# A change to a kernel

A Trainium2 kernel in Tile. Each change is traced through the code before it is run; then its result is given, and at the end why.

## The inputs

From the reference program:

~~~python
D_MODEL = 1024
BATCH = 1
SEQ = 512
DEPTH = 1
CTX_LEN = 256
GRID_W = 64
ATTN_HEADS = 8
ATTN_KV_HEADS = 2
ATTN_GROUP = ATTN_HEADS // ATTN_KV_HEADS
HEAD_DIM = 128
ROPE_AXIS_DIM = HEAD_DIM // 2
ROPE_THETA = 10000.0
Q_BLOCK = 128
GDN_HEADS = 8
GDN_DK = 128
GDN_DV = 128
GDN_CHUNK = 64
SHORT_CONV = 3
D_FF = 2816
FFN_CONV = 3
NORM_EPS = 1e-6
ATTN_Q_W = ATTN_HEADS * HEAD_DIM
ATTN_KV_W = ATTN_KV_HEADS * HEAD_DIM
GDN_QK_W = GDN_HEADS * GDN_DK
GDN_V_W = GDN_HEADS * GDN_DV
GDN_CONV_W = 2 * GDN_QK_W + GDN_V_W
IN_SPLITS = (ATTN_KV_W, ATTN_KV_W, GDN_CONV_W, 2 * GDN_HEADS, 2 * GDN_HEADS, ATTN_Q_W, GDN_V_W, 2 * D_MODEL)
CTX_COLS = 2 * ATTN_KV_W + GDN_CONV_W + 4 * GDN_HEADS
IN_COLS = CTX_COLS + ATTN_Q_W + GDN_V_W + 2 * D_MODEL
kernel_name = 'hybrid_gqa_gdn_convffn_prefix_block'
_drawn_inputs = setup_inputs
def setup_inputs(seed: int = 0) -> dict:
    key = jax.random.key(seed)
    ks = jax.random.split(key, 22)
    f32 = jnp.float32
    def dense(k, shape, fan_in, s=1.0):
        return s * (fan_in ** -0.5) * jax.random.normal(k, shape, f32)
    dt = jnp.exp(jax.random.uniform(ks[10], (DEPTH, 2, GDN_HEADS), f32,
                                    minval=math.log(1e-3), maxval=math.log(1e-1)))
    return {
        'x': jax.random.normal(ks[0], (BATCH, SEQ, D_MODEL), f32),
        'c': jax.random.normal(ks[1], (BATCH, D_MODEL), f32),
        'ctx': jax.random.normal(ks[2], (BATCH, CTX_LEN, D_MODEL), f32),
        'c_ctx': jax.random.normal(ks[3], (D_MODEL,), f32),
        'w_mod': dense(ks[4], (DEPTH, D_MODEL, 6 * D_MODEL), D_MODEL, 0.5),
        'b_mod': 0.02 * jax.random.normal(ks[5], (DEPTH, 6 * D_MODEL), f32),
        'w_in': dense(ks[6], (DEPTH, D_MODEL, IN_COLS), D_MODEL),
        'q_norm_w': 1.0 + 0.05 * jax.random.normal(ks[7], (DEPTH, HEAD_DIM), f32),
        'k_norm_w': 1.0 + 0.05 * jax.random.normal(ks[8], (DEPTH, HEAD_DIM), f32),
        'conv_qkv_w': dense(ks[9], (DEPTH, SHORT_CONV, GDN_CONV_W), SHORT_CONV),
        'a_log': jnp.log(jax.random.uniform(ks[11], (DEPTH, 2, GDN_HEADS), f32, minval=1.0, maxval=16.0)),
        'dt_bias': dt + jnp.log(-jnp.expm1(-dt)),
        'gdn_norm_w': 1.0 + 0.05 * jax.random.normal(ks[12], (DEPTH, GDN_DV), f32),
        'w_pa': dense(ks[13], (DEPTH, ATTN_Q_W, D_MODEL), ATTN_Q_W),
        'w_pd': dense(ks[14], (DEPTH, GDN_V_W, D_MODEL), GDN_V_W),
        'w_out': dense(ks[15], (DEPTH, D_MODEL, D_MODEL), D_MODEL),
        'w_up': dense(ks[16], (DEPTH, D_MODEL, 2 * D_FF), D_MODEL),
        'ffn_conv_w': dense(ks[17], (DEPTH, FFN_CONV, 2 * D_FF), FFN_CONV),
        'ffn_conv_b': 0.02 * jax.random.normal(ks[18], (DEPTH, 2 * D_FF), f32),
        'w_down': dense(ks[19], (DEPTH, D_FF, D_MODEL), D_FF),
        'final_norm_w': 1.0 + 0.05 * jax.random.normal(ks[20], (D_MODEL,), f32),
    }
def setup_inputs(seed=0):
    import zlib
    import numpy as np
    out = dict(_drawn_inputs(seed))
    spreads = {}
    factors = {'ctx': 5.821,
     'c_ctx': 3.131,
     'b_mod': 2.933,
     'q_norm_w': 8.0,
     'k_norm_w': 8.0,
     'gdn_norm_w': 8.0,
     'ffn_conv_b': 8.0}
    for name, (base, spread) in spreads.items():
        noise = np.random.default_rng([zlib.crc32(name.encode()), seed]).standard_normal(out[name].shape)
        drawn = base * np.exp(spread * noise) if base else spread * noise
        out[name] = jnp.asarray(drawn.astype(out[name].dtype))
    for name, factor in factors.items():
        out[name] = (out[name] * factor).astype(out[name].dtype)
    return out
~~~

## The kernel

This version passes the check below. Parts that the changes do not touch are left out, as marked.

~~~python
from contextlib import ExitStack
import concourse.bass as bass
import concourse.tile as tile
from concourse import mybir
F32 = mybir.dt.float32
F32R = mybir.dt.float32r
AF = mybir.ActivationFunctionType
ALU = mybir.AluOpType
AX = mybir.AxisListType
PSUM = bass.MemoryType.PSUM
DRAM = bass.MemoryType.DRAM
P = 128
D = 1024
KT = 8
NL = 512
NCX = 256
NA = NL + NCX
DFF = 2816
NFF = DFF // P
EPS = 1e-6
HD = 128
NH = 8
NP = 4
BIG = 1e30
NG, NX = 4, 1
NRM = "dve"
SOLVE = 2500000
POPS = (1, 3, 5, 7)
CHUNK, WK, W0, W1, RI, RS, RO = 1, 10, 76, 0, 3.0, 2.8, 2.0
RI0 = 2.4
NB = 6 - NX
# ... lines 32 to 45 stand in the diff
DAT = [(int(DA[i]), int(DA[i + 1])) for i in range(0, len(DA), 2)]
KPIN, LAG, FQ = 1, 3, 4
LPIN = 1
LORD = 'x0 x1 x2 w0 w1 h0 h1 w2 w3 w4 w5 w6 w7'
WB = 8
P0 = 1
GL = 4
UH = 3
OH = 3
D0, D1 = 4, 10
U0, U1 = 2, 5
RW = 10
AKP = 18
SPOOL = [int(c) for c in '123']
AP2 = 7
PIN = 1
RA = .6
F0, F1, F2, F3 = 3, 1, 1, 1
HCO, QO = 16, 16
AQ, AK, AM, AR = 24, 10, 32, 10
C_ID, C_ONE, C_MS, C_MI, C_TRI = 0, 128, 256, 512, 768
# ... lines 67 to 73 stand in the diff
    pinned = [False]
    class Ordered:
        def matmul(self, *a, **k):
            i = nc.tensor.matmul(*a, **k)
            return tc.keep_in_program_order(i) if pinned[0] else i
        def transpose(self, *a, **k):
            i = nc.tensor.transpose(*a, **k)
            return tc.keep_in_program_order(i) if pinned[0] else i
    T = Ordered()
    class Pairs(list):
        def __getitem__(self, i):
            if not isinstance(i, tuple):
                return list.__getitem__(self, i)
            return list.__getitem__(self, i[1] // 2)[:, i[1] % 2, i[2]]
    es = ExitStack()
    def dump(name, ap):
        if dbg is not None and name in dbg:
            SP.dma_start(dbg[name], ap)
# ... lines 92 to 98 left out
    def tt(out, a, b, op, eng=None):
        put((eng or V).tensor_tensor(out=out, in0=a, in1=b, op=op))
    def ts(out, a, s1, op0, s2=None, op1=None, eng=None):
        if op1 is None:
            (eng or V).tensor_scalar(out=out, in0=a, scalar1=s1, scalar2=None, op0=op0)
        else:
            (eng or V).tensor_scalar(out=out, in0=a, scalar1=s1, scalar2=s2, op0=op0, op1=op1)
    def stt(out, a, s, b, op0, op1):
        V.scalar_tensor_tensor(out=out, in0=a, scalar=s, in1=b, op0=op0, op1=op1)
    def act(out, a, f=AF.Copy, **kw):
        put(A.activation(out, a, f, **kw))
    def split(hi, lo, src):
        act(hi, src)
        tt(lo, src, hi, ALU.subtract)
    def mm3(ps, wh, wl, xh, xl, k, n):
        T.matmul(ps, wh, xh, start=(k == 0), stop=False)
        T.matmul(ps, wh, xl, start=False, stop=False)
        T.matmul(ps, wl, xh, start=False, stop=(k == n - 1))
    def mm(ps, a, b, start=True, stop=True):
        T.matmul(ps, a, b, start=start, stop=stop)
    with es:
        cp = es.enter_context(tc.tile_pool(name="cp", bufs=1))
        dp = es.enter_context(tc.tile_pool(name="dp", bufs=1, space=DRAM))
        ws = es.enter_context(tc.tile_pool(name="ws", bufs=2))
# ... lines 123 to 133 left out
        cr = es.enter_context(tc.tile_pool(name="cr", bufs=1, side="right"))
        cst = cr.tile([P, C_TRI], F32, name="cst")
        with sooner():
            SP.dma_start(cst[:, 0:C_MS], consts[:, 0:C_MS])
        ident = cst[:, C_ID:C_ID + 128]
        ones = cst[:, C_ONE:C_ONE + 128]
        msk_s = (cst[:, C_MS:C_MS + 128], cst[:, C_MS + 128:C_MS + 256])
        msk_i = (cst[:, C_MI:C_MI + 128], cst[:, C_MI + 128:C_MI + 256])
        cpad = cp.tile([P, S_END + 128], F32, name="col")
        col = cpad[:, 0:S_END]
        with sooner():
            SP.dma_start(col, cols)
        for o in (8, 32):
            ts(col[:, S_BMOD + o:S_BMOD + o + 8], col[:, S_BMOD + o:S_BMOD + o + 8], 1.0, ALU.add)
        mhalf = cp.tile([P, 32], F32, name="mhalf")
        V.memset(mhalf, -0.5)
        half6 = cpad[:, S_END:S_END + 6]
        G.memset(half6, 0.5)
        epss = {v: cpad[:, S_END + 6 + i:S_END + 7 + i] for i, v in enumerate((1.0, 4.0, 512.0))}
        for v, t in epss.items():
            G.memset(t, v * EPS)
        mod = cr.tile([P, 48], F32, name="mod")
        modc = cp.tile([P, 16], F32, name="modc")
        def rsqrt(out, a, s, eps):
            n = a.shape[1]
            ts(out, a, s, ALU.mult, eps, ALU.add)
            tt(out, out, mhalf[:, 0:n], ALU.pow, G)
# ... lines 161 to 163 left out
        def transpose(out, in_):
            T.transpose(out, in_, ident)
        def mbank():
            return mmp.tile([P, 512], F32, name="mb", tag="mm")
        def m2bank():
            return mmp2.tile([P, 512], F32, name="mc", tag="mc")
        def xbank():
            return xps.tile([P, 4, P], F32, name="xb", tag="x")
        flat = lambda t: t.rearrange("p a b -> p (a b)")
        def load_w(src, nk=KT, pool=None, bufs=OH, n=None):
            raw = ws.tile([P, 1024], F32, name="wraw", tag="wraw", bufs=2)
            hi = (pool or ws).tile([P, 1024], F32R, name="whi", tag="whi", bufs=bufs if pool else 3)
            lo = (pool or ws).tile([P, 1024], F32R, name="wlo", tag="wlo", bufs=bufs if pool else 3)
            n = n or nk * P
            with first() if pool is None else ExitStack():
                SP.dma_start(raw[:, 0:n], src)
                act(hi[:, 0:n], raw[:, 0:n])
                tt(lo[:, 0:n], raw[:, 0:n], hi[:, 0:n], ALU.subtract, G if pinned[0] and POOLW else V)
            return hi, lo
        def gemm(ps, w, xh, xl, k0=0, n=KT, tot=KT):
            hi, lo = w
            for k in range(n):
                ks = slice(k * P, k * P + P)
                mm3(ps, hi[:, ks], lo[:, ks], xh[:, k0 + k, :], xl[:, k0 + k, :], k0 + k, tot)
# ... lines 188 to 208 left out
        hxp = hx_es.enter_context(tc.tile_pool(name="hxp", bufs=1, side="right"))
        hxH = hxp.tile([P, KT, NL], F32R, name="hxH")
        hxL = Pairs()
        hx_pair = lambda dt: hxp.tile([P, 2, NL], dt, name="hxL", tag="hxL", bufs=KT // 2)
        st_es = ExitStack()
        stp = st_es.enter_context(tc.tile_pool(name="stp", bufs=1, side="right", reuse_waits="tile"))
        hc_es = ExitStack()
        hcp = hc_es.enter_context(tc.tile_pool(name="hcp", bufs=1, side="right"))
        hcH = hcp.tile([P, KT, NCX], F32R, name="hcH")
        hcL = Pairs()
        hc_pair = lambda dt: hcp.tile([P, 2, NCX], dt, name="hcL", tag="hcL", bufs=KT // 2)
        def cbuf():
            return stp.tile([P, NA], F32, name="co", tag="co", bufs=3)
        def gemm_steps(ps, w, xh, xl, n=KT, k0=0, tot=KT):
            hi, lo = w
# ... lines 224 to 242 left out
        def conv_proj(tile_idx, out, with_ctx):
# ... lines 244 to 246 left out
            t1 = stp.tile([P, NA], F32, name="t1", tag="t1", bufs=2)
# ... lines 248 to 254 left out
        def tokens(h, part, src):
# ... lines 256 to 260 left out
            def piece(c0, m):
                pb = xbank()
                for i in range(m):
                    transpose(pb[:, i, :], src[:, (c0 + i) * P:(c0 + i + 1) * P])
                with first():
                    if part == 1:
                        act(o[:, c0 * P:(c0 + m) * P], flat(pb)[:, 0:m * P])
                    if part != 2:
                        for i in range(m):
                            act(pb[:, i, :], pb[:, i, :], AF.Square, accum_out=kss[:, c0 + i:c0 + i + 1])
                    if part == 2:
                        for i in range(c0, c0 + m):
                            act(o[:, i * P:(i + 1) * P], pb[:, i - c0, :], AF.Copy, scale=hks[h][:, i:i + 1])
            def finish():
                with first():
                    if part != 0:
                        SP.dma_start((None, ktd, vtd)[part][h], o)
                    if part != 2:
                        rr, q = (rkq, rkk)[part][h], (128.0, 1.0)[part]
                        act(rr, kss[:, 0:n], AF.Identity, scale=q, bias=epss[4 * q])
                        tt(rr, rr, mhalf[:, 0:n], ALU.pow, G)
                    if part == 1:
                        act(hks[h], kss[:, 0:n], AF.Identity, scale=0.25, bias=epss[1.0])
                        tt(hks[h], hks[h], half6, ALU.pow, G)
# ... lines 285 to 290 left out
        def defer(fn, age):
            late.append((tick[0] + age, fn))
# ... lines 293 to 300 left out
        def head_out(h, part, o):
            if part != 2:
                SP.dma_start((qTd, kTd)[part][h], o[:, 0:(NL if part == 0 else NA)])
            defer(lambda: tokens(h, part, o), (AQ, age[0], age[0])[part])
        def z_proj(h):
            ps = mbank()
            yield from gemm_steps(ps, load_w(w_cm[24 + h]), hxH, hxL)
            with first():
                tz = stp.tile([P, 512], F32, name="tz", tag="t1", bufs=2)
                act(tz, ps, AF.Tanh, scale=0.5)
                o = cbuf()
                stt(o[:, 0:NL], tz, 1.0, ps, ALU.add, ALU.mult)
                SP.dma_start(szd[h], o[:, 0:NL])
        def gate_proj(c, pool=None):
            ps = mbank()
            yield from gemm_steps(ps, load_w(w_cm[32 + c]), hxH, hxL)
            with first():
                o = pool.tile([P, NL], F32, name="go", tag="gt", bufs=2) if pool else cbuf()
                act(o[:, 0:NL], ps, AF.Tanh, scale=0.5)
                SP.dma_start(tdr[c], o[:, 0:NL])
        def late_mods():
            cw = lmp[0].tile([P, D], F32, name="cw")
            ms = lmp[0].tile([P, 32], F32, name="ms")
            def row():
                return lmp[0].tile([P, D], F32, name="wl", tag="wl", bufs=2)
            SP.dma_start(cw, rows[R_C:R_END].partition_broadcast(P))
            th = row()
            act(th, cw, AF.Tanh, scale=0.5)
            stt(cw, th, 1.0, cw, ALU.add, ALU.mult)
            yield
            for j in range(24):
                wl = row()
                SP.dma_start(wl, w_mod2[j])
                tc.keep_in_program_order(V.scalar_tensor_tensor(out=wl, in0=wl, scalar=0.5, in1=cw, op0=ALU.mult, op1=ALU.mult,
                                                                accum_out=ms[:, j:j + 1]))
                if j % 8 == 7:
                    tt(mod[:, 9 + j:17 + j], ms[:, j - 7:j + 1], col[:, S_BMOD + 9 + j:S_BMOD + 17 + j], ALU.add)
                yield
        def gate_mods(pool, fs):
            two_rows = lambda: fs.tile([P, 2, D], F32, name="wl2", tag="ot")
            cw = pool.tile([P, D], F32, name="cw2")
            ms = pool.tile([P, 8], F32, name="ms2")
            SP.dma_start(cw, rows[R_C:R_END].partition_broadcast(P))
            th = two_rows()
            act(th[:, 0], cw, AF.Tanh, scale=0.5)
            stt(cw, th[:, 0], 1.0, cw, ALU.add, ALU.mult)
            yield
            for j in range(0, 8, 2):
                wl = two_rows()
                SP.dma_start(wl, w_mod2[24 + j:26 + j].rearrange("j p d -> p j d"))
                yield
                for i in range(2):
                    tc.keep_in_program_order(V.scalar_tensor_tensor(out=wl[:, i], in0=wl[:, i], scalar=0.5, in1=cw, op0=ALU.mult,
                                                                    op1=ALU.mult, accum_out=ms[:, j + i:j + i + 1]))
                yield
            tt(mod[:, 40:48], ms, col[:, S_BMOD + 40:S_BMOD + 48], ALU.add)
# ... lines 357 to 362 left out
        order = [(h + i % 2, part) for h in range(0, NH, 2) for i, part in enumerate((1, 1, 2, 2))]
# ... lines 364 to 371 left out
        with m1_es:
            m1 = m1_es.enter_context(tc.tile_pool(name="m1", bufs=1))
            mps = m1_es.enter_context(tc.tile_pool(name="mps", bufs=NB, space=PSUM))
            xs = []
            wms = []
            def ordered_load(out, in_):
                i = SP.dma_start(out, in_)
                if LPIN:
                    tc.keep_in_program_order(i)
            hw = []
            for op in LORD.split():
                i = int(op[1])
                with sooner():
                    if op[0] == "w":
                        wms.append(m1.tile([P, 4, 512], F32, name="wm", tag="in", bufs=WB))
                        ordered_load(wms[i], w_mod1[i // 2, i % 2])
                    elif op[0] == "h":
                        h, part = order[i]
# ... lines 390 to 406 stand in the diff
            cs32 = m1.tile([P, KT, 32], F32, name="cs32")
            G.memset(cs32, 0.0)
# ... lines 409 to 425 stand in the diff
                if k0 == 0:
                    mpm[nb] = mps.tile([P, 512], F32, name="pm", tag="pm", bufs=PMB)
                ps = mpm[nb]
                for k in range(k0, k1):
                    q = slice(32 * (k % 4), 32 * (k % 4) + 32)
                    mm(ps[q], cs32[:, k, :], wms[2 * nb + k // 4][:, k % 4, :], k < 4, k >= 4)
                if k1 == KT:
                    mrows[nb] = m1.tile([P, 512], F32, name="mrow", tag="mrow", bufs=2)
                    act(mrows[nb], ps)
            def mod_cols(nb, mrow):
                pst = xbank()[:, 0, 0:8].rearrange("p (a b) -> p a b", b=2)
                for i in range(4):
                    mm(pst[:, i, :], mrow[:, i * P:(i + 1) * P], sel)
                ks = slice(2 * nb, 2 * nb + 2)
# ... lines 440 to 489 stand in the diff
                if what == "g":
                    with sooner():
                        gemv(i)
                elif what in "ab":
                    with sooner():
                        gemv(i, 0 if what == "a" else 4, 4 if what == "a" else KT)
                elif what == "m":
                    with sooner():
                        mod_cols(i, mrows[i])
# ... lines 499 to 507 stand in the diff
                elif what in "qr":
                    early_proj(i, slice(0, 1) if what == "q" else slice(1, NS))
                else:
                    early_proj(i)
            for op in ORD.split():
                step(op[0], int(op[1:]))
            pinned[0] = False
            for (h, part), (ps, pc) in zip(order[:NS], hps):
                o = cbuf()
                t1 = stp.tile([P, NA], F32, name="t1", tag="t1", bufs=2)
                conv_taps(t1, 8 * part + h, pc, 0, NCX)
                conv_taps(t1, 8 * part + h, ps, NCX, NL)
                conv_silu(o, t1, NA)
                head_out(h, part, o)
        dump("mod", mod)
        dump("modc", modc)
        v3 = lambda t: t.rearrange("p (a b) -> p a b", b=128)
        def decays(g1):
            rowt = g1.tile([P, 32], F32, name="rowt")
            SP.dma_start(rowt, rows[R_A:R_C].partition_broadcast(P))
            trt = g1.tile([P, 2, P], F32, name="trt")
            SP.dma_start(flat(trt), consts[:, C_TRI:C_COS])
# ... lines 530 to 534 left out
            s1 = g1.tile([P, 96], F32, name="s1")
            s2 = g1.tile([P, 96], F32, name="s2")
            pl = g1.tile([P, 96], F32, name="pl")
            v4 = lambda t: t.rearrange("p (d h c) -> p d h c", d=2, h=8)
            for d in range(2):
                act(v4(beta)[:, d], psc[:, :, d * 8:d * 8 + 8].rearrange("p c h -> p h c"), AF.Tanh, scale=0.5)
                tt(v4(da)[:, d], psc[:, :, 16 + d * 8:24 + d * 8].rearrange("p c h -> p h c"),
                   rowt[:, 16 + d * 8:24 + d * 8].unsqueeze(2).to_broadcast([P, 8, 6]), ALU.add)
            ts(beta, beta, 1.0, ALU.add, 0.5, ALU.mult)
            act(rowt[:, 0:16], rowt[:, 0:16], AF.Exp)
            act(e1, da, AF.Abs)
            act(e1, e1, AF.Exp, scale=-1.0)
            ts(s1, e1, 2.0, ALU.add)
            V.reciprocal(s1, s1)
            tt(s1, s1, e1, ALU.mult)
            tt(s2, s1, s1, ALU.mult)
            ts(pl, s2, 1.0 / 15, ALU.mult)
            for c in (13, 11, 9, 7, 5, 3):
                stt(pl, pl, 1.0 / c, s2, ALU.add, ALU.mult)
            stt(pl, pl, 1.0, s1, ALU.add, ALU.mult)
            ts(pl, pl, 2.0, ALU.mult)
            stt(da, da, 0.0, pl, ALU.max, ALU.add)
            for d in range(2):
                tt(v4(da)[:, d], v4(da)[:, d], rowt[:, d * 8:d * 8 + 8].unsqueeze(2).to_broadcast([P, 8, 6]), ALU.mult)
            ts(da, da, -1.0, ALU.mult)
# ... lines 560 to 563 left out
            mm(pg[:, 0:48], tri[0], da[:, 0:48])
            mm(pg[:, 48:96], tri[1], da[:, 48:96])
            mm(pg[:, 128:224], ones, da)
            V.tensor_copy(gam, pg[:, 0:96])
            ts(ngam, gam, -1.0, ALU.mult)
            act(eg, gam, AF.Exp)
            tt(kdec, pg[:, 128:224], gam, ALU.subtract)
# ... lines 571 to 573 left out
            pgt = xbank()[0:96, 0, :]
            T.transpose(pgt, gam, ident)
            gsb = g1.tile([96, P], F32, name="gsb")
            V.tensor_copy(gsb, pgt)
            SP.dma_start(gamdr, gsb)
        at_es = ExitStack()
        ap_ = at_es.enter_context(tc.tile_pool(name="ap", bufs=1))
        KH = ap_.tile([P, 2, NA], F32R, name="KH")
        KL = ap_.tile([P, 2, NA], F32R, name="KL")
# ... lines 583 to 585 left out
        QH = [ap_.tile([P, 2, NL], F32R, name=f"QH{i}") for i in range(4)]
        QL = [ap_.tile([P, 2, NL], F32R, name=f"QL{i}") for i in range(4)]
        kv_es = ExitStack()
        with kv_es:
            kvp = kv_es.enter_context(tc.tile_pool(name="kvp", bufs=1, reuse_waits="tile"))
            kps = kv_es.enter_context(tc.tile_pool(name="kps", bufs=1, space=PSUM, reuse_waits="tile"))
# ... lines 592 to 595 left out
            for (o, ti, r) in ((kA, 0, R_KW), (kB, 1, R_KS), (qA, 0, R_QW), (qB, 1, R_QS)):
                tt(v3(o), v3(tabs[:, ti, :]), wrow[:, r:r + 128].unsqueeze(1).to_broadcast([P, 4, 128]), ALU.mult, G if TG else V)
            def rope(out, src, ta, tb, tmp):
                tt(v3(out), v3(src), ta.unsqueeze(1).to_broadcast([P, 2, 128]), ALU.mult)
                b4 = tb.rearrange("p (a two f) -> p a two f", two=2, f=32)
                for hf in range(2):
                    for h in range(2):
                        s5 = src[:, h * 128:h * 128 + 128].rearrange("p (a two f) -> p a two f", two=2, f=32)
                        o5 = tmp[:, h * 128:h * 128 + 128].rearrange("p (a two f) -> p a two f", two=2, f=32)
                        tt(o5[:, :, hf, :], s5[:, :, 1 - hf, :], b4[:, :, hf, :], ALU.mult)
                tt(out, out, tmp, ALU.add)
            def columns(blk, t, qt, pt=None):
                if pt is None:
                    pt = kps.tile([P, 2, P], F32, name="pt", tag="pt", bufs=2)
                for j in range(2):
                    transpose(pt[:, j, :], qt[:, j * 128:j * 128 + 128])
                ts_ = slice(t * P, t * P + P)
                hi, lo = (KH, KL) if blk == 0 else (QH[blk - 2], QL[blk - 2])
                split(hi[:, :, ts_], lo[:, :, ts_], pt)
# ... lines 615 to 617 left out
            for blk in range(6):
                if blk == 1:
                    w2 = [load_w(w_av[:, 864 * i:864 * i + 288 * n], n=288 * n) for i, n in ((0, 3), (1, 3), (2, 2))]
                else:
                    w2 = [load_w(w_aq[max(blk - 1, 0), i], pool=kvp if blk == 5 else None, bufs=2) for i in range(2)]
                wk, wn = (3, 288) if blk == 1 else (4, 256)
                for t in range(6 if blk < 2 else 4):
                    pq = kps.tile([P, 288], F32, name="pq", tag="pq", bufs=NB - 2)[:, 0:wn]
                    tk = t if blk >= 2 else t - 2
                    xh, xl, tk = (hcH, hcL, t) if tk < 0 else (hxH, hxL, tk)
                    sl = slice(tk * P, tk * P + P)
                    for k in range(KT):
                        hi, lo = w2[k // wk]
                        wsl = slice((k % wk) * wn, (k % wk) * wn + wn)
                        T.matmul(pq, xh[:, k, sl], hi[:, wsl], start=(k == 0), stop=False)
                        T.matmul(pq, xl[:, k, sl], hi[:, wsl], start=False, stop=False)
                        T.matmul(pq, xh[:, k, sl], lo[:, wsl], start=False, stop=(k == KT - 1))
# ... lines 635 to 638 left out
                    if blk == 1:
                        split(VH[:, t, :], VL[:, t, :], pq[:, 0:256])
# ... lines 641 to 644 left out
                    if blk == 0:
                        ss = kvp.tile([P, 2], F32, name="kss", tag="kss", bufs=2)
                        rk = kvp.tile([P, 2], F32, name="rk", tag="rk", bufs=2)
                    else:
                        ss = qsc[blk - 2][:, 2 * t:2 * t + 2]
# ... lines 650 to 672 left out
        with at_es:
            at2 = at_es.enter_context(tc.tile_pool(name="at2", bufs=1, reuse_waits="tile"))
            aps = at_es.enter_context(tc.tile_pool(name="aps", bufs=1, space=PSUM, reuse_waits="tile"))
            def scores(h, t):
                sl = slice(t * P, t * P + P)
# ... lines 678 to 692 left out
            def probs(h, t, pm):
# ... lines 694 to 699 left out
                sl = slice((t % 2) * P, (t % 2) * P + P)
                for (k0, n) in ((0, 4), (4, 2)):
                    pt = abank()
# ... lines 703 to 719 left out
            def softmax(h, t, pS):
                mx = at2.tile([P, 4], F32, name="mx", tag="mx", bufs=4)
                pm = at2.tile([P, NA], F32, name="pm", tag="pm", bufs=3)
                sc = qsc[h // 2][:, 2 * t + h % 2:2 * t + h % 2 + 1]
# ... lines 724 to 731 left out
            def decays():
                NN = at2.tile([P, 6, P], F32, name="NN0")
# ... lines 734 to 799 left out
        gq = ge.enter_context(tc.tile_pool(name="gq", bufs=1, reuse_waits="tile"))
# ... lines 801 to 815 left out
        def gdn_prep(p, eng=G):
# ... lines 817 to 829 left out
            NN = gq.tile([P, 12, P], F32, name="NN", align_bytes=2048, tag="NN", bufs=2)
# ... lines 831 to 845 left out
        def gdn_solve(pre, eng):
            kT, gT, NN = pre
            for hh in range(2):
                for (c0, n) in ((0, 4), (4, 2)):
                    pb = gks.tile([P, 4, P], F32, name="pk", tag="pk")
                    for i in range(n):
                        sl = slice((c0 + i) * P, (c0 + i + 1) * P)
# ... lines 853 to 955 left out
        def gdn_scan(p, pre, seqs, nxt):
# ... lines 957 to 982 left out
            for st in range(6):
# ... lines 984 to 1012 left out
                for d in range(2):
                    c = seq[d][st]
                    if st < 5:
                        dk = gpool[0].tile([P, 2, P], F32, name="dk", tag="dk", bufs=2)
                        for hh in range(2):
                            kc = cidx(d, hh, c)
                            act(dk[:, hh, :], pds[d][:, hh, :], AF.Copy,
                                scale=kdec[:, kc:kc + 1])
# ... lines 1021 to 1063 left out
        def gdn_out(p):
            oacc = hold[p]
            oss = gpool[0].tile([P, 8], F32, name="oss", tag="oss", bufs=2)
            for i in range(8):
                junk = gpool[0].tile([P, 2, P], F32, name="gjunk", tag="dk", bufs=2)[:, 0, :]
# ... lines 1069 to 1092 left out
        def gsplit(h):
            if h % 2 == 0:
                if h < 4:
                    ts_ = [gq.tile([P, 32, 32], F32R, name="g_s", align_bytes=2048, tag="q4", bufs=3) for _ in range(2 if h == 0 else 1)]
                    if h == 2:
                        ts_.append(gq.tile([P, 12, P], F32R, name="g_n", align_bytes=2048, tag="NN", bufs=2))
# ... lines 1099 to 1106 left out
                for i in range(2):
                    lo = ts_[1][:, 512 * i:512 * i + 512] if h < 6 else ls[i]
# ... lines 1109 to 1124 left out
        def filler():
# ... lines 1126 to 1128 left out
            gpool.append(ge.enter_context(tc.tile_pool(name="gp", bufs=1, reuse_waits="tile")))
# ... lines 1130 to 1156 left out
            lmp.append(lm_es.enter_context(tc.tile_pool(name="lm", bufs=1, side="right", reuse_waits="tile")))
# ... lines 1158 to 1198 left out
        def paired(w, c, xs, finish, rate, most=NH):
# ... lines 1200 to 1229 left out
        weave(gdn_solve(pre, G if 0 in SPOOL else V), RK)
# ... lines 1231 to 1259 left out
        x1p = es.enter_context(tc.tile_pool(name="x1p", bufs=1, reuse_waits="tile"))
        x1 = [x1p.tile([P, NL], F32, name=f"x1_{c}") for c in range(KT)]
        for c in range(KT):
            SP.dma_start(x1[c], xT[:, c, :])
        with ExitStack() as fe:
            fs = fe.enter_context(tc.tile_pool(name="fs", bufs=1, reuse_waits="tile"))
            HT = NL // 2
# ... lines 1267 to 1270 left out
            def add_sq(c, i):
                sq = fs.tile([P, HT], F32, name="sq", tag="sq", bufs=2)
# ... lines 1273 to 1286 left out
            def token_rows(rc):
                pr = m2bank()[:, 0:HT]
                for t in range(2):
                    dg = fs.tile([P, P], F32, name="dg", tag="dg", bufs=2)
# ... lines 1291 to 1293 left out
            def normed(i, pr):
                for c in range(KT):
                    t = fs.tile([P, HT], F32, name="t2", tag="t2", bufs=3)
                    stt(t, x1[c][:, half(i)], mod[:, 32 + c:33 + c], pr, ALU.mult, ALU.mult)
                    act(h2H[:, c, half(i)], t, AF.Identity, bias=mod[:, 24 + c:25 + c])
                    stt(h2L[:, c, half(i)], t, mod[:, 24 + c:25 + c], h2H[:, c, half(i)], ALU.add, ALU.subtract)
            def out_proj(c, w, cols):
                po = m2bank()[:, cols]
                for k in range(KT):
                    ks = slice(k * P, k * P + P)
                    mm3(po, w[0][:, ks], w[1][:, ks], yt[0][:, k, cols], yt[1][:, k, cols], k, KT)
                with first():
                    stt(x1[c][:, cols], po, mod[:, 16 + c:17 + c], x1[c][:, cols], ALU.mult, ALU.add)
# ... lines 1307 to 1309 left out
            for c in range(KT - OH):
                out_proj(c, load_w(w_out[c]), slice(0, NL))
                for i in range(2):
                    add_sq(c, i)
            tail = list(range(KT - OH, KT))
            ws_ = [load_w(w_out[c], pool=wop) for c in tail]
            rc = pr = None
            for i in range(2):
                for j, (c, w) in enumerate(zip(tail, ws_)):
                    out_proj(c, w, half(i))
                    if i == 1 and j == 0:
                        with first():
                            rc = token_sums(0, sq)
# ... lines 1323 to 1327 left out
                sq = sqn
# ... lines 1329 to 1332 left out
            aH, aL = two(fp, NFF, 192, "a2")
            ups = [h * NFF + j for j in range(NFF) for h in range(2)]
            banks = {}
            def up(ci, w, cols, ks=range(KT)):
                if ci not in banks:
                    banks[ci] = m2bank()
                for k in ks:
                    sl = slice(k * P, k * P + P)
                    mm3(banks[ci][:, cols], w[0][:, sl], w[1][:, sl], h2H[:, k, cols], h2L[:, k, cols], k, KT)
            uu = []
            def up_finish(ci):
# ... lines 1344 to 1346 left out
                act(u, ps, AF.Identity, scale=fw[:, 1:2], bias=col[:, S_FB + ci:S_FB + ci + 1])
                stt(u[:, 1:NL], ps[:, 0:NL - 1], fw[:, 0:1], u[:, 1:NL], ALU.mult, ALU.add)
                stt(u[:, 0:NL - 1], ps[:, 1:NL], fw[:, 2:3], u[:, 0:NL - 1], ALU.mult, ALU.add)
                uu.append(u)
                if len(uu) == 2:
                    g_, v_ = uu
                    act(g_, g_, AF.Silu)
                    tt(g_, g_, v_, ALU.mult)
                    j = ci - NFF
                    split(aH[:, j, :], aL[:, j, :], g_)
                    uu.clear()
            ws_ = [load_w(w_up[ci]) for ci in ups[:UH]]
            for i in range(2):
                for k in range(KT):
                    for ci, w in zip(ups[:UH], ws_):
                        up(ci, w, half(i), (k,))
                    if i == 0 and k == U0:
                        with first():
                            rc = token_sums(1, sq)
# ... lines 1366 to 1371 left out
            for ci in ups[UH:]:
                up(ci, load_w(w_up[ci]), slice(0, NL))
# ... lines 1374 to 1376 left out
            for _ in gates:
# ... lines 1378 to 1381 left out
            def down(po, cols, ws_, at=lambda k: None):
                for (k0, n), w in zip(DK, ws_):
                    for k in range(n):
                        ks = slice(k * P, k * P + P)
                        mm3(po[:, cols], w[0][:, ks], w[1][:, ks], aH[:, k0 + k, cols], aL[:, k0 + k, cols], k0 + k, NFF)
                        at(k0 + k)
            def residual(c, i):
                h = half(i)
                with first():
                    stt(x1[c][:, h], po[:, h], mod[:, 40 + c:41 + c], x1[c][:, h], ALU.mult, ALU.add)
                    return add_sq(c, i)
            def emit(i, pr):
                h = half(i)
                ot = fs.tile([P, 2, D], F32, name="ot", tag="ot").rearrange("p a (b n) -> p (a b) n", n=HT)
                for j in (KT - 1, *range(KT - 1)):
                    if j == KT - 1:
                        stt(ot[:, j, :], x1[j][:, h], fnw(j), pr, ALU.mult, ALU.mult)
                    else:
                        tt(ot[:, j, :], x1[j][:, h], pr, ALU.mult)
                for (c0, n) in ((KT - 1, 1), (0, 3), (3, 2), (5, 2)):
                    SP.dma_start(outT[c0:c0 + n, :, h].rearrange("c p n -> p c n"), ot[:, c0:c0 + n, :])
            for c in range(KT):
                po = m2bank()
                ws_ = [load_w(w_down[c, :, k0 * P:(k0 + n) * P], n) for (k0, n) in DK]
                if c < KT - 1:
                    down(po, slice(0, NL), ws_)
                    for i in range(2):
                        residual(c, i)
                        act(x1[c][:, half(i)], x1[c][:, half(i)], AF.Copy, scale=fnw(c))
            pinned[0] = True
            down(po, half(0), ws_)
            sq = residual(KT - 1, 0)
            rc = []
            def first_half(k):
                with first():
                    if k == D0:
                        rc.append(token_sums(0, sq))
                    elif k == D1:
                        emit(0, token_rows(rc[0]))
            down(po, half(1), ws_, first_half)
            sq = residual(KT - 1, 1)
            emit(1, token_rows(token_sums(1, sq)))
            pinned[0] = False
_OUT = (KT, P, NL)
def _layout(i):
    import numpy as np
    f = lambda a: np.ascontiguousarray(a, dtype=None)
# ... lines 1429 to 1436 stand in the diff
    c = np.arange(P)[None, :]
    n = np.arange(NL)
    inv = (10000.0 ** (-np.arange(0, 64, 2, dtype=np.float32) / 64)).astype(np.float32)
    ang = np.concatenate([(n // 64).astype(np.float32)[:, None] * inv, (n % 64).astype(np.float32)[:, None] * inv], -1)
    ang = ang.reshape(NL, 2, 1, 32)
    cosT = np.broadcast_to(np.cos(ang), (NL, 2, 2, 32)).reshape(NL, 128)
    sinT = np.concatenate([-np.sin(ang), np.sin(ang)], 2).reshape(NL, 128)
    tk = lambda m: m.reshape(4, P, 128).transpose(1, 0, 2).reshape(P, 512)
    a["consts"] = f(np.concatenate([
        eye, np.ones((P, P)),
        np.where(c < s, 0.0, BIG), np.where(c > s, 0.0, BIG),
        np.where(c >= s, 0.0, -BIG), np.where(c <= s, 0.0, -BIG),
        (s <= c), (s >= c),
        tk(cosT), tk(sinT)], 1).astype(np.float32))
    colw = lambda v: np.asarray(v).reshape(-1, P).T
    tap = lambda w: np.asarray(w).reshape(3, -1, P).transpose(2, 1, 0).reshape(P, -1)
    cc = np.stack([np.asarray(i["c"])[0], np.asarray(i["c_ctx"])], 1).reshape(KT, P, 2).transpose(1, 0, 2).reshape(P, 16)
    a["cols"] = f(np.concatenate([
        colw(i["b_mod"][0]), tap(i["conv_qkv_w"][0]), tap(i["ffn_conv_w"][0]), colw(i["ffn_conv_b"][0]),
        colw(i["gdn_norm_w"][0]), colw(i["final_norm_w"]), cc], 1))
    sw = lambda w: np.asarray(w).reshape(2, 2, 32)[:, ::-1].reshape(128)
    qw, kw = np.asarray(i["q_norm_w"])[0], np.asarray(i["k_norm_w"])[0]
    a["rows"] = f(np.concatenate([qw, sw(qw), kw, sw(kw), np.asarray(i["a_log"])[0].reshape(-1),
                                  np.asarray(i["dt_bias"])[0].reshape(-1), np.asarray(i["c"])[0]]))
    wm = np.asarray(i["w_mod"])[0]
    a["w_mod1"] = f(wm[:, :2048].reshape(2, 4, P, 2, 4, 256).transpose(4, 0, 2, 1, 3, 5).reshape(4, 2, P, 4, 512))
    a["w_mod2"] = f(wm[:, 2048:].T.reshape(32, P, D))
    wi = np.asarray(i["w_in"])[0]
    cm = lambda w, nk=KT: f(w.reshape(nk, P, -1, P).transpose(2, 1, 0, 3).reshape(-1, P, nk * P))
    wv = np.concatenate([wi[:, 256:512], wi[:, 3584:3616]], 1)
    a["w_av"] = f(wv.reshape(KT, P, 288).transpose(1, 0, 2).reshape(P, KT * 288))
    wq = np.concatenate([wi[:, 0:256], wi[:, 3616:4640]], 1)
    a["w_aq"] = f(wq.reshape(2, 4, P, 5, 256).transpose(3, 0, 2, 1, 4).reshape(5, 2, P, 1024))
    a["w_cm"] = cm(np.concatenate([wi[:, 512:3584], wi[:, 4640:]], 1))
    for k in ("w_pa", "w_pd", "w_out", "w_up"):
# ... lines 1472 to 1478 stand in the diff
    import concourse.bacc as bacc
    from concourse.bass_utils import run_bass_kernel_spmd
    arrays = _layout(inputs)
    nc = bacc.Bacc("TRN2", target_bir_lowering=False, num_devices=1)
    feed, args = {}, []
    for name in _ORDER:
        arr = arrays[name]
        feed[f"in_{name}_dram"] = arr
        args.append(nc.dram_tensor(f"in_{name}_dram", arr.shape, mybir.dt.from_np(arr.dtype), kind="ExternalInput").ap())
    out = nc.dram_tensor("out_0_dram", _OUT, F32, kind="ExternalOutput").ap()
    with tile.TileContext(nc, schedule_with_timeline_sim=True) as tc:
        hybrid_layer_body(tc, *args, out)
    r = run_bass_kernel_spmd(nc, [feed], core_ids=[0])
    got = r.results[0]["out_0_dram"]
    return np.ascontiguousarray(got.reshape(D, NL).T)[None]
~~~

## The check

Each version is built for the chip and then run in the instruction-level simulator with its race detector on. The run must end, and the outputs must be finite and agree with the reference within bounds. A version can fail by a data race, a semaphore race, a deadlock, NaN or inf, wrong values, a read of memory that it has not written, or a refusal by the build. The simulator fills memory that was never written with NaN and refuses most reads of bytes that still belong to an earlier tile. Tile gives a tile its slot at its first write; tiles of one tag take their slots in the order in which the code first writes them, while other ready work may be reordered; a deadlock over slots is found when the kernel is built. The race detector takes semaphore waits and drains, with what follows from them, as order. Queue order serves between TensorE's matmuls and transposes, except in the row-tile case below; on another engine it does not order a compute instruction's write after an earlier compute instruction's read, whatever the distance. It also counts as data races, when nothing orders them, two engines on one PSUM bank and 32-partition quadrant, reads included; two matmuls from different row tiles of one tiling mode into one bank and quadrant; and two Pool instructions in which different Q7 cores both read or both write the same 16 partitions, the cores being counted from each operand's start partition. A wait on an engine's compute instruction covers its earlier compute instructions. Most reads of SBUF or PSUM bytes last written under another tensor's name are refused, padding included.

## Change 1, to the kernel above

~~~diff
--- before.py
+++ after.py
@@ -32,14 +32,13 @@
 POOLW = 0
 ND, D0U = 4, 6
 KV = 10
-ORD = 'd4 x0 x1 x2 x3 x4 x5 x6 x7 a0 x8 x9 x10 x11 b0 d1 m0 y0 a1 p0 b1 p1 m1 y1 a2 b2 p2 m2 y2 p3 a3 b3 p4 m3 y3 p5 p6 p7'
+ORD = 'd5 s0 d1 t0 s1 d2 s2 d1 t1 c0 a0 b0 c1 m0 y0 d2 p0 a1 p1 b1 m1 y1 d2 a2 p2 b2 q3 m2 y2 r3 a3 b3 p4 q5 m3 y3 r5 p6 p7'
 RK = 1.0
 HB = 2
 WS = [1.0, 1.0, 1.0]
 WY = [2.0, 2.4, 0.8, 0.8, 1.0, 2.4]
 TG = 1
 PMB = 1
-XV, YV = 4, 0
 NS = 2
 MPA, MPD = .25, .14
 DA = '203242'
@@ -67,7 +66,7 @@
 C_COS, C_SIN, C_END = 1024, 1536, 2048
 S_BMOD, S_CW, S_FW, S_FB, S_GNW, S_FNW, S_C, S_END = 0, 48, 120, 252, 296, 297, 305, 321
 R_QW, R_QS, R_KW, R_KS, R_A, R_DT, R_C, R_END = 0, 128, 256, 384, 512, 528, 544, 1568
-def hybrid_layer_body(tc, x, ctxt, xT, consts, cols, rows, w_mod1, w_mod2, w_av, w_aq, w_cm, w_pa, w_pd, w_out,
+def hybrid_layer_body(tc, ctxt, xT, consts, cols, rows, w_mod1, w_mod2, w_av, w_aq, w_cm, w_pa, w_pd, w_out,
                       w_up, w_down, outT, dbg=None):
     nc = tc.nc
     V, A, G, SP = nc.vector, nc.scalar, nc.gpsimd, nc.sync
@@ -390,17 +389,18 @@
                         raw = ws.tile([P, 1024], F32, name="wraw", tag="wraw", bufs=2)
                         ordered_load(raw, w_cm[8 * part + h])
                     else:
-                        xs.append(m1.tile([P, 2, D], F32, name="xs", tag="in", bufs=WB))
-                        ordered_load(xs[i], x[:, 2 * i - 2:2 * i, :] if i else ctxt)
+                        xs.append(m1.tile([P, 2 * D], F32, name="xs", tag="in", bufs=WB))
+                        ordered_load(xs[i], xT[:, 4 * i - 4:4 * i, :].rearrange("p a b -> p (a b)") if i else ctxt)
                 if op[0] == "h":
                     with first():
                         hi, lo = (m1.tile([P, 1024], F32R, name=n, tag=n, bufs=NS) for n in ("whi", "wlo"))
-                        split(hi, lo, raw)
+                        for c in (slice(0, 2 * P), slice(2 * P, 8 * P)):
+                            split(hi[:, c], lo[:, c], raw[:, c])
                         hw.append((hi, lo))
             with sooner():
                 ordered_load(tabs.rearrange("p a b -> p (a b)"), consts[:, C_COS:C_END])
                 ordered_load(wrow, rows[0:512].partition_broadcast(P))
-            SP.dma_start(cst[:, C_MS:C_TRI], consts[:, C_MS:C_TRI])
+                ordered_load(cst[:, C_MS:C_TRI], consts[:, C_MS:C_TRI])
             cs = m1.tile([P, 16], F32, name="cs")
             act(cs, col[:, S_C:S_C + 16], AF.Tanh, scale=0.5)
             stt(cs, cs, 1.0, col[:, S_C:S_C + 16], ALU.add, ALU.mult)
@@ -409,17 +409,18 @@
             ts(cs32[:, :, 0:2], cs.rearrange("p (k two) -> p k two", two=2), 0.5, ALU.mult)
             sel = m1.tile([P, 2], F32, name="sel")
             V.tensor_reduce(out=sel, in_=ident.rearrange("p (b c) -> p c b", c=32)[:, 0:2, :], axis=AX.X, op=ALU.add)
-            ss = m1.tile([P, 6], F32, name="ss")
             rs = m1.tile([P, 6], F32, name="rs")
+            sqs = [[pair(F32) for _ in range(KT // 2)] for pair in (hc_pair, hx_pair)]
             for i in range(3):
-                junk = [hxH[:, k:k + 2, :].rearrange("p a b -> p (a b)") for k in (6, 2)]
-                act(junk[0], xs[i][:, 0, :], AF.Square, accum_out=ss[:, 2 * i:2 * i + 1])
-                V.scalar_tensor_tensor(out=junk[1], in0=xs[i][:, 1, :], scalar=1.0, in1=xs[i][:, 1, :], op0=ALU.mult, op1=ALU.mult,
-                                       accum_out=ss[:, 2 * i + 1:2 * i + 2])
-                sl = slice(2 * i, 2 * i + 2)
-                rsqrt(rs[:, sl], ss[:, sl], 1.0 / D, EPS)
-                for t in range(2):
-                    ts(xs[i][:, t, :], xs[i][:, t, :], rs[:, 2 * i + t:2 * i + t + 1], ALU.mult)
+                x4 = xs[i].rearrange("p (h n) -> p h n", h=(4, 2, 2)[i])
+                for h in range((4, 2, 2)[i]):
+                    sq = flat(sqs[min(i, 1)][h + max(2 * i - 2, 0)])
+                    if h % 2 == 0:
+                        act(sq, x4[:, h, :], AF.Square)
+                    else:
+                        tt(sq, x4[:, h, :], x4[:, h, :], ALU.mult)
+            xk = [[xs[0][:, k * NCX:(k + 1) * NCX] for k in range(KT)],
+                  [xs[1 + k // 4][:, (k % 4) * NL:(k % 4 + 1) * NL] for k in range(KT)]]
             m2 = lambda t, o: t[:, o:o + 16].rearrange("p (s k) -> p s k", s=2)
             wsl = lambda k: slice(k * P, k * P + P)
             def gemv(nb, k0=0, k1=KT):
@@ -440,50 +441,63 @@
                 p4 = pst.rearrange("p (s k) r -> p s k r", s=2)
                 for j, md in enumerate((mod, modc)):
                     tt(m2(md, 0)[:, :, ks], p4[:, :, :, j], m2(col, S_BMOD)[:, :, ks], ALU.add)
-            sides = ((hxH, hxL, mod, hx_pair), (hcH, hcL, modc, hc_pair))
-            stash = [[pair(F32) for _ in range(KT // 2)] for pair in (hx_pair, hc_pair)]
             hcp.tile([P, HCO], F32, name="hco")
-            def x_cols(j):
-                i, kp = j // 4, j % 4
-                dst = stash[1][kp] if i == 0 else stash[0][kp][:, :, 256 * i - 256:256 * i]
-                pt = mps.tile([P, 2, 256], F32, name="pt", tag="pt", bufs=NB - PMB - NS)
-                for a in range(2):
-                    for t in range(2):
-                        transpose(pt[:, a, t * P:(t + 1) * P], xs[i][:, t, wsl(2 * kp + a)])
-                if j % 2 or j < XV:
-                    act(dst, pt)
-                else:
-                    V.tensor_copy(dst, pt)
+            sums, spread = [None] * 2, [None] * 2
+            def sq_sums(i):
+                j = min(i, 1)
+                n = (NCX, NL)[j]
+                if i < 2:
+                    sums[j] = mps.tile([P, 512], F32, name="pm", tag="pm", bufs=PMB)
+                for k in range(KT) if i == 0 else range(4 * i - 4, 4 * i):
+                    q = slice(32 * (k % 4), 32 * (k % 4) + 32)
+                    mm(sums[j][q, 0:n], ones[:, 0:32], sqs[j][k // 2][:, k % 2, :], k < 4, k >= 4)
+                if i != 1:
+                    sc = m1.tile([P, 512], F32, name="sc", tag="mrow", bufs=2)
+                    act(sc[:, 0:n], sums[j][:, 0:n])
+                    sums[j] = sc
+            def rms_cols(j):
+                pst = xbank()
+                for t in range((2, 4)[j]):
+                    mm(pst[:, t, 0:2], sums[j][:, t * P:(t + 1) * P], ones[:, 0:2])
+                sl = slice(2 * j, 2 * j + (2, 4)[j])
+                rsqrt(rs[:, sl], pst[:, 0:(2, 4)[j], 0], 1.0 / (32 * D), EPS)
+            def rms_spread(j):
+                spread[j] = mps.tile([P, 512], F32, name="pt", tag="pt", bufs=NB - PMB - NS)
+                for t in range((2, 4)[j]):
+                    dg = m1.tile([P, P], F32, name="dg", tag="dg", bufs=2)
+                    ts(dg, ident, rs[:, 2 * j + t:2 * j + t + 1], ALU.mult)
+                    mm(spread[j][:, t * P:(t + 1) * P], ones, dg)
             def modulate(kp):
-                for (hh, hl, md, pair), st in zip(sides, stash):
+                for j, (hh, hl, md, pair) in ((1, (hxH, hxL, mod, hx_pair)), (0, (hcH, hcL, modc, hc_pair))):
                     n = hh.shape[2]
-                    hfs = []
+                    hl.append(pair(F32R))
                     for a in range(2):
                         k = 2 * kp + a
                         hf = m1.tile([P, n], F32, name="hf", tag="hf%d" % n, bufs=HB)
-                        if n == NL or YV:
-                            ts(hf, st[kp][:, a, :], md[:, 8 + k:9 + k], ALU.mult, md[:, k:k + 1], ALU.add,
-                               G if YV == 2 and n < NL else V)
-                        else:
-                            act(hf, st[kp][:, a, :], AF.Identity, scale=md[:, 8 + k:9 + k], bias=md[:, k:k + 1])
-                        hfs.append(hf)
-                    hl.append(pair(F32R))
-                    for a in range(2):
-                        split(hh[:, 2 * kp + a, :], hl[kp][:, a, :], hfs[a])
+                        stt(hf, xk[j][k], md[:, 8 + k:9 + k], spread[j][:, 0:n], ALU.mult, ALU.mult)
+                        act(hh[:, k, :], hf, AF.Identity, bias=md[:, k:k + 1])
+                        stt(hl[kp][:, a, :], hf, md[:, k:k + 1], hh[:, k, :], ALU.add, ALU.subtract)
             hps = []
             def early_proj(k, heads=slice(0, NS)):
                 if not hps:
                     for _ in range(NS):
                         hps.append((mbank(), mps.tile([P, NCX], F32, name="pc", tag="pc", bufs=NS)))
-                for (ps, pc), (hi, lo) in list(zip(hps, hw))[heads]:
-                    mm3(pc, hi[:, wsl(k)], lo[:, wsl(k)], hcH[:, k, :], hcL[:, k, :], k, KT)
-                    mm3(ps, hi[:, wsl(k)], lo[:, wsl(k)], hxH[:, k, :], hxL[:, k, :], k, KT)
+                some = list(zip(hps, hw))[heads]
+                for i, (xh, xl) in enumerate(((hxH, hxL), (hcH, hcL))):
+                    for pp, (hi, lo) in some:
+                        mm(pp[i], hi[:, wsl(k)], xh[:, k, :], k == 0, False)
+                        mm(pp[i], lo[:, wsl(k)], xh[:, k, :], False, False)
+                    for pp, (hi, lo) in some:
+                        mm(pp[i], hi[:, wsl(k)], xl[:, k, :], False, k == KT - 1)
             pinned[0] = True
             mrows, mpm = {}, {}
-            wz = hxH[:, 5, :]
+            wz = m1.tile([P, NL], F32R, name="wz")
             V.memset(wz.bitcast(F32), 0.0)
             def warm(n):
-                pz = mps.tile([P, 512], F32, name="pt", tag="pt", bufs=NB - PMB - NS)
+                if spread[0] is None:
+                    pz = mps.tile([P, 512], F32, name="pt", tag="pt", bufs=NB - PMB - NS)
+                else:
+                    pz = mps.tile([P, 512], F32, name="pm", tag="pm", bufs=PMB)
                 for i in range(4 * n):
                     mm(pz, wz[:, 0:P], wz)
             def step(what, i):
@@ -499,9 +513,9 @@
                 elif what == "d":
                     with sooner():
                         warm(i)
-                elif what == "x":
+                elif what in "stc":
                     with sooner():
-                        x_cols(i)
+                        {"s": sq_sums, "t": rms_cols, "c": rms_spread}[what](i)
                 elif what == "y":
                     with first():
                         modulate(i)
@@ -1429,8 +1443,7 @@
     a = {}
     x = np.asarray(i["x"])[0]
     cx = np.asarray(i["ctx"])[0]
-    a["x"] = f(x.reshape(4, P, D).transpose(1, 0, 2))
-    a["ctxt"] = f(cx.reshape(2, P, D).transpose(1, 0, 2))
+    a["ctxt"] = f(cx.T.reshape(KT, P, NCX).transpose(1, 0, 2).reshape(P, KT * NCX))
     a["xT"] = f(x.T.reshape(KT, P, NL).transpose(1, 0, 2))
     eye = np.eye(P, dtype=np.float32)
     s = np.arange(P)[:, None]
@@ -1472,7 +1485,7 @@
         a[k] = cm(np.asarray(i[k])[0])
     a["w_down"] = cm(np.asarray(i["w_down"])[0], NFF)
     return a
-_ORDER = ["x", "ctxt", "xT", "consts", "cols", "rows", "w_mod1", "w_mod2", "w_av", "w_aq", "w_cm", "w_pa", "w_pd",
+_ORDER = ["ctxt", "xT", "consts", "cols", "rows", "w_mod1", "w_mod2", "w_av", "w_aq", "w_cm", "w_pa", "w_pd",
           "w_out", "w_up", "w_down"]
 def kernel(**inputs):
     import numpy as np
~~~

### Trace

1. Hunks in order.
   - `ORD` is new, with steps s, t, c in place of x; `XV, YV` go.
   - The signature, `_ORDER` and `_layout` drop `x`; `ctxt` becomes [128, 2048].
   - `xs` tiles become flat [P, 2048], tag "in" (8 bufs), loaded from `ctxt` (i=0) and `xT`.
   - `split` of the early weights runs in two column ranges.
   - The mask load joins the ordered loads.
   - `ss`, `junk` and the in-place scaling go. `sqs` take the hcL/hxL slots and `xk` gives views of `xs`.
   - `x_cols` goes; `sq_sums`, `rms_cols` and `rms_spread` come (tags pm, mrow, x, pt, dg).
   - `modulate` and `early_proj` are rewritten; `wz` moves from `hxH` to `m1`; `warm` chooses pt or pm.

2. Arguments and layouts. The parameters now start `tc, ctxt, xT, consts`, and `_ORDER` starts `"ctxt", "xT", "consts"`, so `*args` lines up. `cx.T.reshape(KT, P, NCX).transpose(1, 0, 2)` puts feature 128k+p, token n at [p, 256k+n]. `xT[:, 4 * i - 4:4 * i, :]` gives k 0..3 for i=1 and 4..7 for i=2, 4·512 = 2048 elements, equal to the tile. The views `xs[0][:, k * NCX:...]` and `xs[1 + k // 4][:, (k % 4) * NL:...]` match. No printed line of `hybrid_layer_body` still reads `x`.

3. Squares. For i=0, h runs 0..3, each piece is 512 wide (two k of 256), and the target is `sqs[0][h + max(-2, 0)]`, tiles 0..3. For i=1, pieces are 1024 wide into `sqs[1][0..1]`; for i=2 into `sqs[1][2..3]`. Every tile is written whole. `tt` reads one tile twice from the same start partition, so the quadrant hazard between two Vector inputs does not arise.

4. `sq_sums`. s0: k=0..3 start quadrants 0..3, k=4..7 accumulate into the same quadrants over columns 0:256. The Trainium skill's "PSUM — Partial Sum Buffer" says that a start clears written-bits only for the bank and the quadrants written, so starting quadrant 1 leaves quadrant 0 alone. s1 starts k 0..3 in the second pm tile and s2 adds k 4..7. Could anything take the only pm slot between s1 and s2? Only `d2` stands there, and `spread[0]` is still None, so it takes pt. The group stays whole.

5. Scale. Each of the 32 rows of a quadrant holds the same two-k sum. `rms_cols` sums over 128 partitions, giving 32 times the total, and `1.0 / (32 * D)` cancels it. t0 reads `sc` columns 0:256, exactly what `act(sc[:, 0:n], ...)` wrote. t1 reads 0:512. `rs[:, 0:2]` and `rs[:, 2:6]` cover six columns. The GpSimd power reads `rs` and `mhalf`, both SBUF. Vector reads the PSUM column `pst[:, 0:n, 0]`, which the two-column matmuls wrote.

6. `rms_spread`. With `dg` diagonal, ones.T @ dg has the token factor in every row. Four single-matmul groups go to disjoint columns of one bank; a later start clears bits, not data, and none of these accumulates. j=0 fills 0:256 and `modulate` reads `0:n` with n=256. The first use of `dg`, `ident`, is in the early `cst` load.

7. PSUM slots: pm 1, pt 5−1−2 = 2, pc 2, total 5 as before, each at most 2 KiB. pt order: d5, d1, d2, d1, then c0 and c1. After c0 both slots end up with the spread tiles until y3. Does a later warm ask for pt? `spread[0]` is set, so the two later `d2` take pm. The first lies after b0 and before a1, the second after b1 and before a2; each earlier pm tile has been copied by `act(mrows[nb], ps)`. No warm falls between an a and its b. The xbank slot is handed t0, t1, m0 and on, each read before the next needs it.

8. mrow slots: sc(s0), sc(s2), mrow0, and so on with two buffers. mrow0 needs t0's reads, earlier in TensorE order. It does not block.

9. Tag "in" is the sharp question: 3 xs plus 8 wm tiles on 8 slots. Loads x0 x1 x2 w0..w4 fill them. `xs[0]` and `xs[2]` now live until y3, which needs m3 and b3, hence `wms[7]`; `xs[1]` lives until y1. If w5 had to take x0's slot, a cycle would follow. Slots are allocated from the free pool at the first write, so w5 takes w0's slot after a0, w6 takes w1's after b0, w7 takes w2's after a1. Then gemv 2's second half needs w5, and gemv 3 needs w6 and w7, all later in `ORD`. What precedes a1 on TensorE? p0, which needs y0, h0 and h1; those loads come before w5. Nothing before a1 needs the tables or masks queued behind w7. The chain is acyclic under free-pool allocation.

10. Does a pinned load conflict with the pinned matmuls that free its slot? The ordered loads are on SP, the matmuls on TensorE. The old w5 load already depended on later pinned TensorE reads of the "in" tiles, so an order across engines would have closed a cycle in the version that built.

11. `modulate`. `hl.append(pair(F32R))` takes a slot of `sqs`; all `sqs` readers, s0..s2, precede y0 and none wait on y0. y0..y3 are sequential, so `hl[kp]` is the tile just appended. `stt(hf, xk, md, spread)` has one SBUF tensor, one PSUM tensor and a pointer scalar, so it stays within one PSUM tensor input. The value is x(1+scale)r; `act` adds the shift, and `hl` is hf+shift−hh, the same form as `normed`.

12. `early_proj`. In `pp[i]`, i=0 pairs `ps` with hx and i=1 pairs `pc` with hc. Start falls on the first matmul at k=0 and stop on the last at k=7; each group owns its bank. Order: y0 then p0 p1; y1 then p2 q3, r3 later; y2 then p4 q5; y3 then r5 p6 p7. Both heads receive all eight k. `hxH[:, k, :]` and `hcH[:, k, :]` are written before their reads.

13. `wz` is memset whole before the first warm, under its own name; the bitcast form is kept. The split ranges 0:256 and 256:1024 cover all of `hi` and `lo`.

14. m1 grows by wz 2048 + dg 1024 less `ss`, 24 bytes of data. Visible bytes: in 65536, whi/wlo 16384, mrow 4096, hf 6144, cs32 1024, wz and dg 3072, small 128; hx and hc 49216; co and t1 15360; cst and mod 3264; ws 32768; cp 1988; tabs and wrow 6144 by their load sizes. Together that is 205124, against about 208 KiB usable. The gate vectors and the tiles of `tokens` are left out, so this total cannot be formed fully; the margin is unproved, though nothing printed exceeds it.

15. Weighing. No printed fault appears. The riskiest access is the load of w5 to w7 while all three `xs` stay live; free-pool allocation with a0, b0, a1 releasing w0, w1, w2 closes it. Residual risks are SBUF space, then a slot deadlock. The forecast is that the version passes.

Verdict before the run: it passes the check (chance of passing: 80 in 100).

### Result

The version passed the check.

## Why change 1 passed

A near version deadlocked:

~~~text
DeadlockException: Deadlock detected!
Tile wm_255 (needed by I-256, InstDMACopy from kernel.py::377) is waiting for a slot of tag 'in' of pool 'm1' (bufs=8); all of that tag's slots are held by wm_245, wm_247, wm_249, wm_251, wm_253, xs_219, xs_221, xs_223.
Tile pt_408 (needed by I-409, InstMatmult from kernel.py::76) is waiting for a slot of tag 'pt' (without tag= or offset=, a tile's tag is its name) of pool 'mps' (bufs=2); all of that tag's slots are held by pt_352, pt_370.
[cut]
~~~

From that version to this one (the hunks that bear on the fault; 2 others are left out):

~~~diff
--- before.py
+++ after.py
@@ -33,5 +33,5 @@
 ND, D0U = 4, 6
 KV = 10
-ORD = 'd5 s0 d1 t0 s1 d2 s2 d1 t1 c0 a0 b0 c1 m0 y0 d2 p0 a1 p1 b1 m1 y1 a2 d2 p2 b2 q3 m2 y2 r3 a3 b3 p4 q5 m3 y3 r5 p6 p7'
+ORD = 'd5 s0 d1 t0 s1 d2 s2 d1 t1 c0 a0 b0 c1 m0 y0 d2 p0 a1 p1 b1 m1 y1 d2 a2 p2 b2 q3 m2 y2 r3 a3 b3 p4 q5 m3 y3 r5 p6 p7'
 RK = 1.0
 HB = 2
@@ -492,5 +495,8 @@
             V.memset(wz.bitcast(F32), 0.0)
             def warm(n):
-                pz = mps.tile([P, 512], F32, name="pt", tag="pt", bufs=NB - PMB - NS)
+                if spread[0] is None:
+                    pz = mps.tile([P, 512], F32, name="pt", tag="pt", bufs=NB - PMB - NS)
+                else:
+                    pz = mps.tile([P, 512], F32, name="pm", tag="pm", bufs=PMB)
                 for i in range(4 * n):
                     mm(pz, wz[:, 0:P], wz)
~~~

The place nearest to breaking is tag `pt`: `NB - PMB - NS` = 5 − 1 − 2 = 2 slots. `rms_spread` fills both, at c0 and c1, and `modulate` reads `spread[j]` until y3. The order still holds two later `d2` steps. `if spread[0] is None` sends them to tag `pm`, whose single tile is already copied out by `act(mrows[nb], ps)`.

In the near version `warm` always took `pt`. Counting one id per tile and instruction, pt_352 is c0's tile, pt_370 c1's, and pt_408 with I-409 the `d2` after y0. Its matmul waits for slots freed only after y3, while the pinned TensorE order puts y3's inputs behind it. By the same count wm_255 is w7, with w2 to w6 and the three `xs` holding tag `in`. The read that frees w2 is a1, behind that `d2`, so this wait is a consequence.

Moving the second `d2` ahead of a2 belongs to the same cure. On `pm`, between a2 and b2, it would ask for the one slot that the open sum holds (not run).

The rule comes from the message: a tile cannot be first written while all slots of its tag are held. Tile finds this while building, so nothing reaches a chip.

The trace in hindsight. The forecast was right. Step 7 decided it: `spread[0]` is set, "so the two later `d2` take pm", with both later warms placed after b0 and after b1, outside every a/b pair. The near run confirms the holders it named.

Step 9's slot map also agrees with the ids: w0 and w1 were released to w5 and w6, and w7 waited for w2. It was ranked riskiest in step 15, though the near fault lay in step 7's tag. Step 10 partly guessed how pins act across engines; the pass settles that for this build. Step 14's 205124 bytes recounts correctly, but omits tiles made in the left-out lines, as the step says; the pass settles that the build found space.

To carry over. When a tile becomes long-lived under a tag that throwaway work also uses, count that tag's slots at each later request in the pinned order, and check that a substitute tag is free there, including between the two halves of an open sum.
